# A change to a kernel

A Trainium2 kernel in raw Bass for eight cores. Each change is traced through the code before it is run; then its result is given, and at the end why.

## The inputs

From the reference program:

~~~python
D_MODEL = 1024
BATCH = 4
SEQ = 4096
DEPTH = 1
MEM_LEN = 256
EPS = 1e-6
CONV_WIDTH = CONV_HEADS = None
CONV_K = 3
CONV_GROUPS = 8
CONV_DIM = D_MODEL
GM_HEADS = 8
GM_HEAD_DIM = D_MODEL // GM_HEADS
GM_DIM = GM_HEADS * GM_HEAD_DIM
CHUNK = 128
MIX_DIM = CONV_DIM + GM_DIM
IN_DIM = 4 * CONV_DIM + 3 * GM_DIM
X_HEADS = 4
X_HEAD_DIM = D_MODEL // X_HEADS
kernel_name = "hybrid_shortconv_gmlp_memxattn_block"
def setup_inputs(seed: int = 0) -> dict:
    key = jax.random.key(seed)
    ks = jax.random.split(key, 20)
    f32 = jnp.float32
    L = DEPTH
    nrm = lambda k, shape, scale: jax.random.normal(k, shape, f32) * scale
    return {
        "x": nrm(ks[0], (BATCH, SEQ, D_MODEL), 1.0),
        "mem": nrm(ks[1], (BATCH, MEM_LEN, D_MODEL), 1.0),
        "norm_mix_g": 1.0 + nrm(ks[2], (L, D_MODEL), 0.02),
        "w_in": nrm(ks[3], (L, D_MODEL, IN_DIM), D_MODEL ** -0.5),
        "conv_w": nrm(ks[4], (L, CONV_K, CONV_DIM), CONV_K ** -0.5),
        "gm_ln_g": 1.0 + nrm(ks[5], (L, GM_DIM), 0.02),
        "gm_ln_b": nrm(ks[6], (L, GM_DIM), 0.02),
        "gm_ws": nrm(ks[7], (L, GM_HEADS, CHUNK, CHUNK), 0.5 * CHUNK ** -0.5),
        "gm_bs": 1.0 + nrm(ks[8], (L, GM_HEADS, CHUNK), 0.02),
        "w_out": nrm(ks[9], (L, MIX_DIM, D_MODEL), MIX_DIM ** -0.5),
        "norm_x_g": 1.0 + nrm(ks[10], (L, D_MODEL), 0.02),
        "norm_mem_g": 1.0 + nrm(ks[11], (L, D_MODEL), 0.02),
        "w_q": nrm(ks[12], (L, D_MODEL, D_MODEL), D_MODEL ** -0.5),
        "w_kv": nrm(ks[13], (L, D_MODEL, 2 * D_MODEL), D_MODEL ** -0.5),
        "w_xo": nrm(ks[14], (L, D_MODEL, D_MODEL), D_MODEL ** -0.5),
        "norm_final_g": 1.0 + nrm(ks[15], (D_MODEL,), 0.02),
    }
~~~

## The kernel

This version passes the check below. Parts that the changes do not touch are left out, as marked.

~~~python
import numpy as np
from contextlib import ExitStack
import concourse.bass as bass
import concourse.mybir as mybir
from concourse.bass_utils import run_bass_kernel_spmd
F32 = mybir.dt.float32
BF16 = mybir.dt.bfloat16
AF = mybir.ActivationFunctionType
ALU = mybir.AluOpType
EPS = 1e-6
NCORES = 8
TOK = 2048
NT = 16
D = 1024
NSLOT = 7
PF = 3
NXS = 13
STAGE = list(range(5, 16)) + [1, 2]
NX1 = 4
NS2 = 3
REGB = 35200
W_EL = 8192
class Arena:
    def __init__(self, base_ap, nelem):
        self.base = base_ap
        self.n = nelem
        self.off = 0
    def alloc(self, free_shape, dtype):
        n = int(np.prod(free_shape))
        nb = n * (2 if dtype == F32 else 1)
        nb = (nb + 15) // 16 * 16
        assert self.off + nb <= self.n, ("arena overflow", self.off, nb, self.n)
# ... lines 33 to 41 left out
        elif len(free_shape) == 4:
            ap = ap.rearrange("p (a b c d) -> p a b c d", a=free_shape[0], b=free_shape[1], c=free_shape[2])
        return ap
GROUPS = [(kind, j, tg) for tg in range(2) for j in range(2) for kind in ("gc", "xa")]
GROUPS += [(kind, 2, tg) for tg in range(2) for kind in ("gc", "xa")]
# ... lines 47 to 52 left out
    GROUPS += [(kind, _j, tg) for tg in range(4) for kind in ("za", "gb")]
FOLD = [("M", k, hp) for k in range(8) for hp in range(2)] + [("O", c, cg) for c in range(8) for cg in range(2)]
def zb_groups(j):
    return [g for tg in range(4) for g in (("zb", j, tg), FOLD[4 * j + tg])]
def v_groups(i):
    return [("v", i, tt) for tt in range(4)]
def u_groups(i):
    return [("u", 4 * (i // 4) + hh, i % 4) for hh in range(4)]
for _j in range(7):
    GROUPS += zb_groups(_j)
GROUPS += v_groups(0) + zb_groups(7) + v_groups(1)
for _i in range(6):
    GROUPS += u_groups(_i) + v_groups(_i + 2)
GROUPS += u_groups(6) + u_groups(7)
GNO = {g: n for n, g in enumerate(GROUPS)}
KNO = {}
for _k in ("gc", "xa", "za", "gb", "zb", "v", "u", "k", "vt", "M", "O"):
    for _n, _g in enumerate([g for g in GROUPS if g[0] == _k]):
        KNO[_g] = _n + 1
BLOCKS = [(kind, j) for j in range(3) for kind in ("gc", "xa")]
BLOCKS += [(kind, j) for j in range(3) for kind in ("za", "gb")]
for _j in range(3, 8):
    BLOCKS += [("gc", _j), ("xa", _j), ("za", _j), ("gb", _j)]
BLOCKS += [("zb", j) for j in range(8)]
BLOCKS += [("u", j) for j in range(8)]
BNO = {b: n for n, b in enumerate(BLOCKS)}
COL = {"gb": 0, "gc": 1024, "xa": 2048, "za": 3072, "u": 4096, "zb": 5120}
NORM = list(range(16)) + [17, 18]
NPOS = {i: n + 1 for n, i in enumerate(NORM)}
ON_ACT = [1, 2, 5, 9, 10, 13]
ON_DVE = [i for i in NORM if i not in ON_ACT]
def build_program():
    nc = bass.Bass("TRN2", target_bir_lowering=False)
    def din(name, shape):
        return nc.dram_tensor(name, list(shape), F32, kind="ExternalInput").ap()
    x_d = din("x", [TOK, D])
    xh_d = din("xh", [128, 16])
    mem_d = din("mem", [256, D])
    w_in_d = din("w_in", [48 * 128, D])
    w_v_d = din("w_v", [D, D])
    w_out_d = din("w_out", [2048, D])
    w_qt_d = din("w_qt", [D, D])
    w_kv_d = din("w_kv", [D, 2048])
    w_xo_d = din("w_xo", [D, D])
    gx_d = din("gx", [128, 8])
    gmem_d = din("gmem", [128, 8])
    gfin_d = din("gfin", [128, D])
    gmix_d = din("gmix", [1, D])
    gmix8_d = din("gmix8", [128, 8])
    convw_d = din("convw", [128, 24])
    lng_d = din("lng", [128, 8])
    lnb_d = din("lnb", [128, 8])
    ws_d = din("ws", [128, 1024])
    bsb_d = din("bsb", [128, 1024])
    tril_d = din("tril", [128, 128])
    ident_d = din("ident", [128, 128])
    out_d = nc.dram_tensor("out", [TOK, D], F32, kind="ExternalOutput").ap()
    w_v_v = w_v_d.rearrange("(k p) n -> p k n", p=128)
    w_out_v = w_out_d.rearrange("(k p) n -> p k n", p=128)
    w_qt_v = w_qt_d.rearrange("(k p) n -> p k n", p=128)
    w_kv_v = w_kv_d.rearrange("(k p) n -> p k n", p=128)
    w_xo_v = w_xo_d.rearrange("(k p) n -> p k n", p=128)
    with ExitStack() as es:
        def sb(name, shape, dt):
            return es.enter_context(nc.sbuf_tensor("sb_" + name, list(shape), dt))
        def sem(name):
            return es.enter_context(nc.semaphore("s_" + name))
        regA = sb("regA", [128, 16400], BF16)
        mixT = sb("mixT", [128, 16, 2048], BF16)
        wout = sb("wout", [128, 16, 1024], BF16)
        kT = sb("kT", [128, 8, 256], BF16)
        vT = sb("vT", [128, 8, 256], BF16)
        ident = sb("ident", [128, 128], BF16)
        onesb = sb("onesb", [128, 128], BF16)
        gx = sb("gx", [128, 8], F32)
        gmem = sb("gmem", [128, 8], F32)
        convw = sb("convw", [128, 24], F32)
        lng = sb("lng", [128, 8], F32)
        lnb = sb("lnb", [128, 8], F32)
        mhalf = sb("mhalf", [128, 4], F32)
        regB = sb("regB", [128, REGB], BF16)
        psf = [es.enter_context(nc.psum_tensor("ps%d" % b, [128, 512], F32)) for b in range(8)]
        psT = {b: psf[b][:, :].bitcast(BF16) for b in range(4, 8)}
        hT = regA[:, 0:16400].rearrange("p (k n) -> p k n", k=8)
        wkv = wout[:, :, :].rearrange("p j n -> p (j n)").rearrange("p (k n) -> p k n", k=8)
        wqt = wout[:, 0:8, :]
        wxo = wout[:, 8:16, :]
        wv = [wout[:, 4 * cg:4 * cg + 4, :].rearrange("p j n -> p (j n)").rearrange("p (k n) -> p k n", k=8)
              for cg in range(2)]
        vo = regB[:, 0:W_EL].rearrange("p (k n) -> p k n", k=8)
        ar = Arena(regB, REGB)
        ybuf = ar.alloc([2, 2050], BF16)
        gcs = ar.alloc([2, 512], BF16)
        gch = ar.alloc([16], BF16)
        ccv = ar.alloc([2, 512], BF16)
        gbc = ar.alloc([2, 512], BF16)
        gbs = ar.alloc([2, 512], BF16)
        mT = ar.alloc([8, 256], BF16)
        assert ar.off >= W_EL, ar.off
        x1_off = ar.off
        hn = ar.alloc([4, 1024], BF16)
        sqj = ar.alloc([2, 1024], BF16)
        gmixb = ar.alloc([1024], F32)
        wsb = ar.alloc([8, 128], BF16)
        trilb = ar.alloc([128], BF16)
        late_end = ar.off
        wblk = ar.alloc([NSLOT, 8, 128], BF16)
        gv0 = ar.alloc([4, 512], BF16)
        nmr = ar.alloc([2, 16], F32)
        spt = ar.alloc([2, 512], BF16)
# ... lines 163 to 175 left out
        ss = ar.alloc([19], F32)
        rs = ar.alloc([19], F32)
        tms = ar.alloc([19], F32)
        Rb = ar.alloc([8, 128], F32)
# ... lines 180 to 198 left out
        PT = ar.alloc([2, 8, 128], BF16)
# ... lines 200 to 214 left out
        LASTP = ((0, 512), (512, 768), (768, 1024))
        def xst(i):
            return mixT[:, STAGE[i % NXS if i < 16 else i - 14], :].bitcast(F32)
        def yrow(j):
            if j == 2:
                return mixT[:, 3:5, :].rearrange("p j n -> p (j n)")[:, 0:2050]
            return ybuf[:, j % 2, :]
        def haloat(j):
            return 4 * j if j < 3 else 0
        def tbank(i):
            return psT[4 + i % 4]
        def dst_of(i):
            if i < 16:
                return hT, 2 + i * 128, 0, 128
            return mT, (i - 17) * 128, 0, 128
        s_ident, s_grow, s_gmem, s_gx = sem("ident"), sem("grow"), sem("gmem"), sem("gx")
        s_convw, s_lng, s_lnb, s_bsb = sem("convw"), sem("lng"), sem("lnb"), sem("bsb")
        s_wsb, s_tril, s_gfin = sem("wsb"), sem("tril"), sem("gfin")
        s_x = {i: sem("x%d" % i) for i in NORM}
        s_wb = [sem("wb%d" % n) for n in range(NSLOT)]
        s_wkv = [sem("wkv%d" % n) for n in range(4)]
        s_wout = [sem("wout%d" % n) for n in range(4)]
        s_wqt, s_wxo = sem("wqt"), sem("wxo")
        s_wv = [sem("wv%d" % n) for n in range(2)]
        s_x1 = [sem("x1_%d" % n) for n in range(NX1)]
        s_st = [sem("st%d" % n) for n in range(NX1)]
        s_xh, s_gmix8 = sem("xh"), sem("gmix8")
        s_const, s_idb, s_gp, s_gmixb = sem("const"), sem("idb"), sem("gp"), sem("gmixb")
        s_sd, s_rsm = sem("sd"), sem("rsm")
        s_hq, s_hs, s_hm, s_hd = sem("hq"), sem("hs"), sem("hm"), sem("hd")
        s_hr, s_hg, s_hh = sem("hr"), sem("hg"), sem("hh")
        s_sq, s_tms, s_rs, s_hn, s_T = sem("sq"), sem("tms"), sem("rs"), sem("hn"), sem("T")
        s_hTa, s_hTd = sem("hTa"), sem("hTd")
        s_mm = sem("mm")
        s_of = {k: sem("ev_" + k) for k in ("gc", "xa", "za", "gb", "zb", "v", "u", "k", "vt", "M", "O")}
        s_halo, s_gch, s_yh = sem("halo"), sem("gch"), sem("yh")
        s_cv, s_gbc, s_a = sem("cv"), sem("gbc"), sem("a")
        s_wsm, s_wsT, s_wct, s_wsum, s_rb = sem("wsm"), sem("wsT"), sem("wct"), sem("wsum"), sem("rb")
        s_st4, s_mv, s_t4, s_r4, s_p4, s_n4 = sem("st4"), sem("mv"), sem("t4"), sem("r4"), sem("p4"), sem("n4")
        s_ab, s_sp, s_spt, s_bu, s_b = sem("ab"), sem("sp"), sem("spt"), sem("bu"), sem("b")
        s_s1, s_xa1, s_sqa, s_tma, s_rsa = sem("s1"), sem("xa1"), sem("sqa"), sem("tma"), sem("rsa")
        s_xb, s_nT, s_tb, s_sc, s_mx, s_nb = sem("xb"), sem("nT"), sem("tb"), sem("sc"), sem("mx"), sem("nb")
        s_E, s_rd, s_P, s_PT, s_pt, s_xo = sem("E"), sem("rd"), sem("P"), sem("PT"), sem("pt"), sem("xo")
        s_dx, s_dp = [sem("dx0"), sem("dx1")], [sem("dp0"), sem("dp1")]
        s_xa2, s_sqb, s_tmb, s_rsb, s_fin = sem("xa2"), sem("sqb"), sem("tmb"), sem("rsb"), sem("fin")
        s_table, s_d13, s_r13 = sem("table"), sem("d13"), sem("r13")
        s_q14, s_d14, s_r14, s_g14, s_f14 = sem("q14"), sem("d14"), sem("r14"), sem("g14"), sem("f14")
        s_q15, s_t15, s_d15, s_r15, s_g15, s_f15 = sem("q15"), sem("t15"), sem("d15"), sem("r15"), sem("g15"), sem("f15")
        def back_of(i):
            return (s_hTa, ON_ACT.index(i) + 1) if i in ON_ACT else (s_hTd, ON_DVE.index(i) + 1)
        def n_act(upto):
            return len([i for i in ON_ACT if i in upto])
        def n_dve(upto):
            return len([i for i in ON_DVE if i in upto])
        def ringno(j, tg):
            return 4 * j + tg
        def pairno(j, tg):
            return KNO["gc", j, tg] - 1
        def haloes(j):
            return max(1, j - 1)
        def head(m):
            return 4 * (m // 16) + m % 4, m // 4 % 4
        S1B, SCB, OUTB, XTB, PTB = (6, 7), (0, 1), (2, 3), 4, 5
        SPB = (3, 4, 5)
        def pe_transpose(e, i):
            e.wait_ge(s_hn, NPOS[i])
            before = [t for t in NORM[:NPOS[i] - 1] if t % 4 == i % 4]
            if before:
                gone, val = back_of(before[-1])
                e.wait_ge(gone, val)
            pT = tbank(i)
            for kc in range(8):
                ins = e.transpose(out=pT[:, kc * 128:(kc + 1) * 128], in_=hn[:, i % 4, kc * 128:(kc + 1) * 128],
                                  identity=ident[:])
            ins.then_inc(s_T, 1)
        def pe_bank(e, g):
            n = GNO[g]
            if n >= 3:
                was = GROUPS[n - 3]
                e.wait_ge(s_of[was[0]], KNO[was])
            return psf[n % 3]
        def pe_group(e, kind, j, tg):
            bi = BNO[kind, j]
            slot = bi % NSLOT
            if tg == 0:
                e.wait_ge(s_wb[slot], 16 * (bi // NSLOT + 1))
            ps = pe_bank(e, (kind, j, tg))
            for k in range(8):
                ins = e.matmul(out=ps[:, :], lhsT=wblk[:, slot, k, :], rhs=hT[:, k, 2 + tg * 512:2 + (tg + 1) * 512],
                               start=(k == 0), stop=(k == 7))
            ins.then_inc(s_mm, 1)
        def pe_piece(e, kind, j, tg, tt):
            bi = BNO[kind, j]
            slot = bi % NSLOT
            if tt == 0:
                if tg == 0:
                    e.wait_ge(s_wb[slot], 16 * (bi // NSLOT + 1))
                pe_bank(e, (kind, j, tg))
            there, val = back_of(4 * tg + tt)
            e.wait_ge(there, val)
            ps = psf[GNO[kind, j, tg] % 3]
            lo = 2 + (4 * tg + tt) * 128
            for k in range(8):
                ins = e.matmul(out=ps[:, tt * 128:(tt + 1) * 128], lhsT=wblk[:, slot, k, :], rhs=hT[:, k, lo:lo + 128],
                               start=(k == 0), stop=(k == 7))
            if tt == 3:
                ins.then_inc(s_mm, 1)
        def pe_hsum(e):
            e.wait_ge(s_const, 5)
            e.wait_ge(s_hs, 1)
            e.matmul(out=psf[3][:, 16:18], lhsT=ones32, rhs=hsum[:], start=True, stop=True).then_inc(s_hm, 1)
        def pe_fill(e, n):
            for _ in range(n):
                e.matmul(out=psf[3][:, :], lhsT=onesb[:], rhs=onesw, start=True, stop=True)
        def pe_halo(e, j):
            if j == 0:
                e.wait_ge(s_hh, 1)
            if j >= 3:
                e.wait_ge(s_gch, haloes(j - 1))
            c = haloat(j)
            for kind, off in (("gc", c), ("xa", c + 2)):
                slot = BNO[kind, j] % NSLOT
                for k in range(8):
                    ins = e.matmul(out=psf[3][:, off:off + 2], lhsT=wblk[:, slot, k, :], rhs=hT[:, k, 0:2],
                                   start=(k == 0), stop=(k == 7))
            if j >= 2:
                ins.then_inc(s_halo, 1)
        def pe_kv(e):
            e.wait_ge(s_hTd, len(ON_DVE))
            for n in range(16):
                kind, c = ("k", n) if n < 8 else ("vt", n - 8)
                if n % 4 == 0:
                    e.wait_ge(s_wkv[n // 4], 16)
                ps = pe_bank(e, (kind, c, 0))
                for k in range(8):
                    ins = e.matmul(out=ps[:, 0:256], lhsT=wkv[:, k, n * 128:(n + 1) * 128], rhs=mT[:, k, :],
                                   start=(k == 0), stop=(k == 7))
                ins.then_inc(s_mm, 1)
        def pe_fold(e, g):
            kind, a, b = g
            ps = pe_bank(e, g)
            if kind == "M":
# ... lines 357 to 359 left out
                for hh in range(2):
                    h = 2 * b + hh
                    for kk in range(2):
                        ins = e.matmul(out=ps[:, hh * 256:(hh + 1) * 256], lhsT=wqt[:, 2 * h + kk, a * 128:(a + 1) * 128],
                                       rhs=kT[:, 2 * h + kk, :], start=(kk == 0), stop=(kk == 1))
            else:
                if (a, b) == (0, 0):
                    e.wait_ge(s_wxo, 16)
# ... lines 368 to 373 left out
        def pe_v(e, i):
            cg, tg = divmod(i, 4)
            if tg == 0:
                e.wait_ge(s_wv[cg], 16)
            for tt in range(4):
                ps = pe_bank(e, ("v", i, tt))
                lo = 2 + (4 * tg + tt) * 128
                for k in range(8):
                    ins = e.matmul(out=ps[:, :], lhsT=hT[:, k, lo:lo + 128], rhs=wv[cg][:, k, :],
                                   start=(k == 0), stop=(k == 7))
                ins.then_inc(s_mm, 1)
        def pe_sp(e, m):
            i, hh = divmod(m, 4)
            j, tg = head(m)
            e.wait_ge(s_ab, 16 * i + 12 + hh + 1)
            if m == 0:
                e.wait_ge(s_rb, 8)
            if m >= 3:
                e.wait_ge(s_spt, m - 2)
            for ck in range(4):
                ins = e.matmul(out=psf[SPB[m % 3]][:, ck * 128:(ck + 1) * 128],
                               lhsT=gv[i % 2][:, ck, hh * 128:(hh + 1) * 128], rhs=WcT[:, j, :], start=True, stop=True)
            ins.then_inc(s_sp, 1)
        def pe_s1(e, t, cg):
            if t >= 1:
                e.wait_ge(s_xa1, 2 * (t - 1) + cg + 1)
            if t % 4 == 0 and cg == 0:
                e.wait_ge(s_b, 4 * (4 + t // 4) + 4)
            for n, jc in enumerate((8, 9, 10, 11, 12, 13, 14, 15, 0, 1, 2, 3, 4, 5, 6, 7)):
                if t == 0 and cg == 0 and jc % 4 == 0:
                    e.wait_ge(s_wout[jc // 4], 16)
                ins = e.matmul(out=psf[S1B[cg]][:, :], lhsT=mixT[:, jc, t * 128:(t + 1) * 128],
                               rhs=wout[:, jc, cg * 512:(cg + 1) * 512], start=(n == 0), stop=(n == 15))
            ins.then_inc(s_s1, 1)
        def pe_xT(e, t):
            e.wait_ge(s_xb, t + 1)
            e.wait_ge(s_spt, 32)
            for kc in range(8):
                ins = e.transpose(out=psT[4][:, kc * 128:(kc + 1) * 128], in_=x1b[:, t % 2, kc * 128:(kc + 1) * 128],
                                  identity=ident[:])
            ins.then_inc(s_nT, 1)
        def pe_scores(e, t, b):
            if b == 0 and t < 15:
                e.wait_ge(s_dx[t % 2], 16 * (t // 2 + 1))
            if b == 0 and t == 15:
                e.wait_ge(s_tb, 1)
            if t == 0:
                e.wait_ge(s_of["u"], 32)
                e.wait_ge(s_of["v"], 32)
            else:
                e.wait_ge(s_E, 4 * (t - 1) + 2 * b + 2)
            for k in range(8):
                ins = e.matmul(out=psf[SCB[b]][:, :], lhsT=x1T[:, t % 2, k, :], rhs=km[:, k, b * 512:(b + 1) * 512],
                               start=(k == 0), stop=(k == 7))
            ins.then_inc(s_sc, 1)
        def pe_PT(e, t):
            e.wait_ge(s_P, 4 * t + 4)
            if t == 15:
                e.wait_ge(s_pt, 1)
            for c in range(8):
                ins = e.transpose(out=psT[5][:, c * 128:(c + 1) * 128], in_=Pb[:, t % 2, c * 128:(c + 1) * 128],
                                  identity=ident[:])
            ins.then_inc(s_PT, 1)
        def pe_out(e, t, cg):
            if cg == 0 and t < 14:
                e.wait_ge(s_dp[t % 2], 16 * (t // 2 + 1))
            if cg == 0 and t >= 14:
                e.wait_ge(s_pt, t - 13)
            if t >= 1:
                e.wait_ge(s_xa2, 2 * (t - 1) + cg + 1)
            for c in range(8):
                ins = e.matmul(out=psf[OUTB[cg]][:, :], lhsT=PT[:, t % 2, c, :], rhs=vo[:, c, cg * 512:(cg + 1) * 512],
                               start=(c == 0), stop=(c == 7))
            ins.then_inc(s_xo, 1)
        def pe_out_part(e, part):
            bank = (OUTB[1], SCB[0])[part - 1]
            lo, hi = LASTP[part]
            if part == 1:
                e.wait_ge(s_xa2, 30)
            else:
                e.wait_ge(s_E, 64)
            for c in range(8):
                ins = e.matmul(out=psf[bank][:, 0:hi - lo], lhsT=PT[:, 1, c, :], rhs=vo[:, c, lo:hi],
                               start=(c == 0), stop=(c == 7))
            ins.then_inc(s_xo, 1)
# ... lines 459 to 489 left out
        def pe_prog(e):
            e.wait_ge(s_const, 5)
            e.wait_ge(s_grow, 16)
            for cg in range(2):
                e.matmul(out=psf[cg][:, :], lhsT=ones32[0:1, :], rhs=grow[0:1, cg * 512:(cg + 1) * 512],
                         start=True, stop=True).then_inc(s_gp, 1)
            e.wait_ge(s_gmixb, 2)
# ... lines 497 to 557 left out
            for j in range(3, 8):
# ... lines 559 to 565 left out
                if j == 4:
                    e.wait_ge(s_wsm, 1)
                    for h in range(8):
                        ins = e.transpose(out=psT[4][:, h * 128:(h + 1) * 128], in_=wsb[:, h, :], identity=ident[:])
                    ins.then_inc(s_wsT, 1)
                if j == 5:
                    e.wait_ge(s_wct, 1)
                    for h in range(8):
                        ins = e.matmul(out=psf[6 + h // 4][:, (h % 4) * 128:(h % 4 + 1) * 128], lhsT=onesb[:],
                                       rhs=WcT[:, h, :], start=True, stop=True)
                    ins.then_inc(s_wsum, 1)
# ... lines 577 to 598 left out
            pe_sp(e, 30)
            e.wait_ge(s_a, 32)
            pe_s1(e, 0, 0)
            pe_sp(e, 31)
            e.wait_ge(s_of["O"], 16)
            pe_s1(e, 0, 1)
            pe_attention(e)
        def act_square(e, i):
            n = NPOS[i]
            e.wait_ge(s_x[i], 16)
            if n >= 3:
                e.wait_ge(s_sq, n - 1)
            e.activation(out=sqj[:, n % 2, :], in_=xst(i), func=AF.Square,
                         accum_out=ss[:, n - 1:n]).then_inc(s_sq, 1)
            if i < 16:
                e.wait_ge(s_sq, n + 1)
                e.activation(out=tms[:, n - 1:n], in_=ss[:, n - 1:n], func=AF.Sqrt, scale=1.0 / D,
                             bias=epsb[:, :]).then_inc(s_sd, 1)
        def act_hsquare(e):
            e.wait_ge(s_xh, 16)
            e.activation(out=sqh, in_=xh, func=AF.Square).then_inc(s_hq, 1)
        def act_hroot(e):
            e.wait_ge(s_hm, 1)
            e.activation(out=hroot[:], in_=psf[3][:, 16:18], func=AF.Sqrt, scale=1.0 / D,
                         bias=epsb[:, :]).then_inc(s_hd, 1)
        def act_back(e, i):
            dst, lo, src, n = dst_of(i)
            e.wait_ge(s_T, NPOS[i])
            pv = tbank(i).rearrange("p (k t) -> p k t", k=8)
            e.activation(out=dst[:, :, lo:lo + n], in_=pv[:, :, src:src + n], func=AF.Copy).then_inc(s_hTa, 1)
        def act_evict(e, g, out, func, width=512):
            n = GNO[g]
            e.wait_ge(s_mm, n + 1)
            e.activation(out=out, in_=psf[n % 3][:, 0:width], func=func).then_inc(s_of[g[0]], 1)
        def act_gc(e, j, tg):
            s = pairno(j, tg)
            if s >= 2:
                e.wait_ge(s_of["xa"], s - 1)
            act_evict(e, ("gc", j, tg), gcs[:, s % 2, :], AF.Copy)
        def act_halo(e, j):
            e.wait_ge(s_halo, haloes(j))
            if j >= 3:
                e.wait_ge(s_yh, j)
            n = 12 if j < 3 else 4
            e.activation(out=gch[:, 0:n], in_=psf[3][:, 0:n], func=AF.Copy).then_inc(s_gch, 1)
        def act_gb(e, j, tg):
            s = ringno(j, tg)
            if s >= 2:
                e.wait_ge(s_gbc, s - 1)
            act_evict(e, ("gb", j, tg), gbs[:, tg % 2, :], AF.Copy)
        def act_v(e, i, tt):
            if i >= 2 and tt == 0:
                e.wait_ge(s_sp, 4 * (i - 2) + 4)
            act_evict(e, ("v", i, tt), gv[i % 2][:, tt, :], AF.Gelu_apprx_tanh)
        def act_u(e, m):
            if m >= 4:
                e.wait_ge(s_bu, m - 3)
            act_evict(e, ("u",) + head(m), gub[:, m % 4, :], AF.Gelu_apprx_tanh)
        def act_norm(e, i, lo, hi):
            for q in range(lo, hi):
                tt, hh = divmod(q, 4)
                if q == lo or q == 8:
                    e.wait_ge(s_n4, 2 * i + q // 8 + 1)
                piece = gv[i % 2][:, tt, hh * 128:(hh + 1) * 128]
                e.activation(out=piece, in_=piece, func=AF.Identity, scale=rs4[:, i % 2, q:q + 1],
                             bias=nmr[:, i % 2, q:q + 1]).then_inc(s_ab, 1)
        def act_sqa(e, t):
            e.wait_ge(s_xa1, 2 * t + 2)
            if t == 15:
                e.wait_ge(s_sqa, t)
            elif t >= 3:
                e.wait_ge(s_sqb, t - 2)
            elif t > 0:
                e.wait_ge(s_sqa, t)
            e.activation(out=sq2, in_=x1[:, t % NX1, :], func=AF.Square,
                         accum_out=ssa[:, t % NS2:t % NS2 + 1]).then_inc(s_sqa, 1)
        def act_sqb(e, t):
            e.wait_ge(s_xa2, 2 * t + 2)
            e.wait_ge(s_sqa, t + 3 if t < 12 else NT)
            if t > 12:
                e.wait_ge(s_sqb, t)
            e.activation(out=sq2, in_=x1[:, t % NX1, :], func=AF.Square,
                         accum_out=ssb[:, t % NS2:t % NS2 + 1]).then_inc(s_sqb, 1)
        def act_exp(e, t):
            for h in range(4):
                if h % 2 == 0:
                    e.wait_ge(s_nb, 2 * t + h // 2 + 1)
                if t >= 2 and h == 0:
                    e.wait_ge(s_dp[t % 2], 16 * (t // 2))
                e.activation(out=Pb[:, t % 2, h * 256:(h + 1) * 256],
                             in_=psf[SCB[h // 2]][:, (h % 2) * 256:(h % 2 + 1) * 256], func=AF.Exp,
                             scale=rsa[:, t % NS2:t % NS2 + 1], bias=nmx[:, t % 2, h:h + 1],
                             accum_out=den[:, t % 2, h:h + 1]).then_inc(s_E, 1)
        def act_PT(e, t):
            e.wait_ge(s_PT, t - 13)
            e.wait_ge(s_xo, 2 * (t - 1))
            e.activation(out=PT[:, t % 2, :, :].rearrange("p c t -> p (c t)"), in_=psT[5][:, :],
                         func=AF.Copy).then_inc(s_pt, 1)
        def act_end(e):
            xl, xm = 14 % NX1, 15 % NX1
            e.wait_ge(s_sqb, 14)
            e.activation(out=d13[:], in_=ssb[:, 13 % NS2:13 % NS2 + 1], func=AF.Sqrt, scale=1.0 / D,
                         bias=epsb[:, :]).then_inc(s_d13, 1)
            e.wait_ge(s_xa2, 30)
            e.activation(out=sq2, in_=x1[:, xl, :], func=AF.Square, accum_out=q14[:]).then_inc(s_q14, 1)
            e.wait_ge(s_q14, 1)
            e.activation(out=d14[:], in_=q14[:], func=AF.Sqrt, scale=1.0 / D, bias=epsb[:, :]).then_inc(s_d14, 1)
            for part, (lo, hi) in enumerate(LASTP):
                e.wait_ge(s_xa2, 31 + part)
                e.activation(out=sq2[:, lo:hi], in_=x1[:, xm, lo:hi], func=AF.Square, scale=1.0 / 32,
                             accum_out=q15[:, part:part + 1]).then_inc(s_q15, 1)
            e.wait_ge(s_q15, 3)
            e.wait_ge(s_t15, 2)
            e.activation(out=d15[:], in_=q15[:, 2:3], func=AF.Sqrt, bias=t15[:, 1:2]).then_inc(s_d15, 1)
            e.wait_ge(s_r14, 1)
            e.wait_ge(s_g14, 2)
            e.activation(out=x1[:, xl, :], in_=xg14, func=AF.Copy, scale=r14[:]).then_inc(s_f14, 1)
            e.wait_ge(s_f14, 1)
            e.dma_start(out=out_d[14 * 128:15 * 128, :], in_=x1[:, xl, :]).then_inc(s_st[xl], 16)
        def act_attention(e):
# ... lines 719 to 728 left out
            act_exp(e, 15)
            e.activation(out=troot[:], in_=epsb[:, :], func=AF.Sqrt).then_inc(s_table, 1)
            act_PT(e, 15)
            act_sqb(e, 13)
            act_end(e)
        def act_prog(e):
            e.wait_ge(s_const, 5)
            e.activation(out=sqj[:, 1, 0:1], in_=epsb[:, :], func=AF.Sqrt).then_inc(s_sq, 1)
            e.wait_ge(s_sq, 1)
        def act_main(e):
# ... lines 739 to 772 left out
            for j in range(3):
                act_gc(e, j, 3)
            e.wait_ge(s_hn, n_act(range(16)) + n_dve(range(16)))
            e.wait_ge(s_sq, 17)
            for j in range(3):
# ... lines 778 to 783 left out
            for j in range(3, 8):
                if j == 4:
                    for c in range(8):
                        act_evict(e, ("k", c, 0), kT[:, c, :], AF.Copy, width=256)
                    for c in range(8):
                        act_evict(e, ("vt", c, 0), vT[:, c, :], AF.Copy, width=256)
                for tg in range(4):
                    act_gc(e, j, tg)
                    if tg == 0:
                        act_halo(e, j)
                if j == 3:
                    e.wait_ge(s_cv, 36)
                    e.wait_ge(s_hn, len(NORM))
                    e.wait_ge(s_sq, len(NORM) + 1)
                if j == 4:
                    e.wait_ge(s_wsT, 1)
                    e.activation(out=WcT.rearrange("p h t -> p (h t)"), in_=psT[4][:, :], func=AF.Copy).then_inc(s_wct, 1)
                for tg in range(4):
                    act_evict(e, ("za", j, tg), mixT[:, j, tg * 512:(tg + 1) * 512], AF.Silu)
# ... lines 803 to 815 left out
                for hh in range(4):
                    act_u(e, 4 * i + hh)
                    act_norm(e, i + 1, 2 * hh, 2 * hh + 2)
                for tt in range(4):
                    act_v(e, i + 2, tt)
                    act_norm(e, i + 1, 8 + 2 * tt, 10 + 2 * tt)
            for hh in range(4):
                act_u(e, 24 + hh)
                act_norm(e, 7, 3 * hh, 3 * hh + 3)
            act_u(e, 28)
            act_norm(e, 7, 12, 14)
            act_u(e, 29)
            act_norm(e, 7, 14, 16)
            act_u(e, 30)
            act_u(e, 31)
            act_attention(e)
        def dve_hn(e, i):
            n = NPOS[i]
            if n == 1:
                e.wait_ge(s_gmixb, 2)
            before = [t for t in NORM[:n - 1] if t % 4 == i % 4]
            if i < 16:
                e.wait_ge(s_sd, n)
                e.reciprocal(out=rs[:, n - 1:n], in_=tms[:, n - 1:n]).then_inc(s_rs, 1)
                e.wait_ge(s_rs, n)
                if before:
                    e.wait_ge(s_T, NPOS[before[-1]])
                ins = e.scalar_tensor_tensor(out=hn[:, i % 4, :], in0=xst(i), scalar=rs[:, n - 1:n], in1=gmixb,
                                             op0=ALU.mult, op1=ALU.mult)
            else:
                e.wait_ge(s_rsm, i - 16)
                e.wait_ge(s_T, NPOS[before[-1]])
                ins = e.tensor_scalar(out=hn[:, i % 4, :], in0=xst(i), scalar1=rs[:, n - 1:n], scalar2=None, op0=ALU.mult)
            ins.then_inc(s_hn, 1)
        def dve_hsum(e):
            e.wait_ge(s_gmix8, 16)
            e.wait_ge(s_hq, 1)
            e.tensor_tensor(out=xhg, in0=xh, in1=gmix8[:, :].unsqueeze(2).broadcast_to([128, 8, 2]),
                            op=ALU.mult).then_inc(s_hg, 1)
            e.tensor_reduce(out=hsum[:], in_=sqh.rearrange("p k t -> p t k"), op=ALU.add,
                            axis=mybir.AxisListType.X).then_inc(s_hs, 1)
        def dve_hnorm(e):
            e.wait_ge(s_hd, 1)
            e.reciprocal(out=hrs[:], in_=hroot[:]).then_inc(s_hr, 1)
            e.wait_ge(s_hr, 1)
            e.wait_ge(s_hg, 1)
            e.tensor_tensor(out=hT[:, :, 0:2], in0=xhg, in1=hrs[:, :].unsqueeze(1).broadcast_to([128, 8, 2]),
                            op=ALU.mult).then_inc(s_hh, 1)
        def dve_back(e, i):
            dst, lo, src, n = dst_of(i)
            e.wait_ge(s_T, NPOS[i])
            pv = tbank(i).rearrange("p (k t) -> p k t", k=8)
            if i < 16:
                ins = e.tensor_copy(out=dst[:, :, lo:lo + n], in_=pv[:, :, src:src + n])
            else:
                ins = e.tensor_tensor(out=dst[:, :, lo:lo + n], in0=pv[:, :, src:src + n],
                                      in1=gmem[:, :].unsqueeze(2).broadcast_to([128, 8, n]), op=ALU.mult)
            ins.then_inc(s_hTd, 1)
        def dve_y(e, j, tg):
            n = GNO["xa", j, tg]
            s = pairno(j, tg)
            e.wait_ge(s_of["gc"], s + 1)
            e.wait_ge(s_mm, n + 1)
            if j >= 3 and tg == 0:
                e.wait_ge(s_cv, 12 * (j - 1))
            e.tensor_tensor(out=yrow(j)[:, 2 + tg * 512:2 + (tg + 1) * 512], in0=psf[n % 3][:, :],
                            in1=gcs[:, s % 2, :], op=ALU.mult).then_inc(s_of["xa"], 1)
        def dve_yh(e, j):
            e.wait_ge(s_gch, haloes(j))
            c = haloat(j)
            e.tensor_tensor(out=yrow(j)[:, 0:2], in0=gch[:, c:c + 2], in1=gch[:, c + 2:c + 4], op=ALU.mult).then_inc(s_yh, 1)
        def dve_conv(e, j, tg):
            s = ringno(j, tg)
            p2 = tg % 2
            y = yrow(j)
            if s == 0:
                e.wait_ge(s_convw, 16)
            e.wait_ge(s_of["xa"], pairno(j, tg) + 1)
            e.wait_ge(s_yh, j + 1)
# ... lines 895 to 908 left out
        def dve_fold(e, g):
# ... lines 910 to 916 left out
            if kind == "M":
                ins = e.tensor_scalar(out=km[:, a, b * 512:(b + 1) * 512], in0=psf[n % 3][:, :], scalar1=gx[:, a:a + 1],
                                      scalar2=None, op0=ALU.mult)
            else:
                ins = e.tensor_copy(out=vo[:, a, b * 512:(b + 1) * 512], in_=psf[n % 3][:, :])
            ins.then_inc(s_of[kind], 1)
        def dve_sp(e, m):
# ... lines 924 to 928 left out
            e.scalar_tensor_tensor(out=spt[:, m % 2, :].rearrange("p (c t) -> p c t", c=4),
                                   in0=psf[SPB[m % 3]][:, :].rearrange("p (c t) -> p c t", c=4), scalar=lng[:, j:j + 1],
                                   in1=Rb[:, j, :].unsqueeze(1).broadcast_to([128, 4, 128]),
                                   op0=ALU.mult, op1=ALU.add).then_inc(s_spt, 1)
# ... lines 933 to 935 left out
        def dve_stats(e, i, tt):
            par = i % 2
            e.wait_ge(s_of["v"], 4 * i + tt + 1)
            if i >= 2 and tt == 0:
                e.wait_ge(s_mv, 16 * (i - 1))
                e.wait_ge(s_n4, 2 * (i - 1))
            for hh in range(4):
                e.bn_stats(out=stt[:, par, 4 * tt + hh, :],
                           in_=gv[par][:, tt, hh * 128:(hh + 1) * 128]).then_inc(s_st4, 1)
            e.wait_ge(s_st4, 16 * i + 4 * tt + 4)
            for hh in range(4):
                e.bn_aggr(out=mvv[:, par, 4 * tt + hh, :], in_=stt[:, par, 4 * tt + hh, :]).then_inc(s_mv, 1)
        def dve_add1(e, t, cg):
            if cg == 0:
                e.wait_ge(s_x1[t % NX1], 16 * (t // NX1 + 1))
            e.wait_ge(s_s1, 2 * t + cg + 1)
            e.tensor_tensor(out=x1[:, t % NX1, cg * 512:(cg + 1) * 512], in0=psf[S1B[cg]][:, :],
                            in1=x1[:, t % NX1, cg * 512:(cg + 1) * 512], op=ALU.add).then_inc(s_xa1, 1)
        def dve_cast(e, t):
            e.wait_ge(s_xa1, 2 * t + 2)
            if t >= 2:
                e.wait_ge(s_dx[t % 2], 16 * (t // 2))
            e.tensor_copy(out=x1b[:, t % 2, :], in_=x1[:, t % NX1, :]).then_inc(s_xb, 1)
        def dve_xT(e, t):
            e.wait_ge(s_nT, 1)
            e.wait_ge(s_sc, 2 * (t - 1))
            e.tensor_copy(out=x1T[:, t % 2, :, :].rearrange("p k t -> p (k t)"), in_=psT[4][:, :]).then_inc(s_tb, 1)
        def dve_max(e, t, b):
            e.wait_ge(s_sc, 2 * t + b + 1)
            e.tensor_reduce(out=smx[:, t % 2, 2 * b:2 * b + 2],
                            in_=psf[SCB[b]][:, :].rearrange("p (h m) -> p h m", h=2), op=ALU.max,
                            axis=mybir.AxisListType.X).then_inc(s_mx, 1)
            e.wait_ge(s_mx, 2 * t + b + 1)
            if b == 0:
                e.wait_ge(s_rsa, t + 1)
            e.tensor_scalar(out=nmx[:, t % 2, 2 * b:2 * b + 2], in0=smx[:, t % 2, 2 * b:2 * b + 2],
                            scalar1=rsa[:, t % NS2:t % NS2 + 1], scalar2=-1.0, op0=ALU.mult,
                            op1=ALU.mult).then_inc(s_nb, 1)
        def dve_share(e, t):
            for b in range(2):
                e.wait_ge(s_E, 4 * t + 2 * b + 2)
                e.reciprocal(out=rden[:, t % 2, 2 * b:2 * b + 2], in_=den[:, t % 2, 2 * b:2 * b + 2]).then_inc(s_rd, 1)
                e.wait_ge(s_rd, 2 * t + b + 1)
                for h in (2 * b, 2 * b + 1):
                    e.tensor_scalar(out=Pb[:, t % 2, h * 256:(h + 1) * 256], in0=Pb[:, t % 2, h * 256:(h + 1) * 256],
                                    scalar1=rden[:, t % 2, h:h + 1], scalar2=None, op0=ALU.mult).then_inc(s_P, 1)
        def dve_add2(e, t, cg):
            e.wait_ge(s_xo, 2 * t + cg + 1)
            e.tensor_tensor(out=x1[:, t % NX1, cg * 512:(cg + 1) * 512], in0=psf[OUTB[cg]][:, :],
                            in1=x1[:, t % NX1, cg * 512:(cg + 1) * 512], op=ALU.add).then_inc(s_xa2, 1)
        def dve_fin(e, t):
            if t == 0:
                e.wait_ge(s_gfin, 16)
            e.wait_ge(s_rsb, t + 1)
            e.scalar_tensor_tensor(out=x1[:, t % NX1, :], in0=x1[:, t % NX1, :], scalar=rsb[:, t % NS2:t % NS2 + 1],
                                   in1=gfin, op0=ALU.mult, op1=ALU.mult).then_inc(s_fin, 1)
        def dve_gain14(e, cg):
            lo, hi = cg * 512, (cg + 1) * 512
            if cg == 0:
                e.wait_ge(s_sc, 32)
            e.wait_ge(s_xa2, 29 + cg)
            e.tensor_tensor(out=xg14[:, lo:hi], in0=x1[:, 14 % NX1, lo:hi], in1=gfin[:, lo:hi],
                            op=ALU.mult).then_inc(s_g14, 1)
        def dve_add_part(e, part):
            lo, hi = LASTP[part]
            bank = (OUTB[0], OUTB[1], SCB[0])[part]
            e.wait_ge(s_xo, 31 + part)
            e.tensor_tensor(out=x1[:, 15 % NX1, lo:hi], in0=psf[bank][:, 0:hi - lo], in1=x1[:, 15 % NX1, lo:hi],
                            op=ALU.add).then_inc(s_xa2, 1)
# ... lines 1005 to 1062 left out
        def dve_prog(e):
            e.wait_ge(s_ident, 16)
            e.tensor_copy(out=ident[:], in_=ident32).then_inc(s_idb, 1)
            for cg in range(2):
                e.wait_ge(s_gp, cg + 1)
                e.tensor_copy(out=gmixb[:, cg * 512:(cg + 1) * 512], in_=psf[cg][:, :]).then_inc(s_gmixb, 1)
            dve_hn(e, 0)
            dve_hn(e, 1)
# ... lines 1071 to 1155 left out
        def pool_rs(e, i):
            n = NPOS[i]
            e.wait_ge(s_sq, n + 1)
            e.tensor_scalar(out=tms[:, n - 1:n], in0=ss[:, n - 1:n], scalar1=1.0 / D, scalar2=EPS, op0=ALU.mult,
                            op1=ALU.add).then_inc(s_tms, 1)
            e.wait_ge(s_tms, i - 16)
            e.tensor_tensor(out=rs[:, n - 1:n], in0=tms[:, n - 1:n], in1=mhalf[:, 0:1], op=ALU.pow).then_inc(s_rsm, 1)
        def pool_blocks(e, lo, hi):
            for bi in range(lo, min(hi, len(BLOCKS))):
                slot = bi % NSLOT
# ... lines 1166 to 1175 left out
        def pool_mix(e, j, tg):
            s = ringno(j, tg)
            mix = mixT[:, j, tg * 512:(tg + 1) * 512]
            e.wait_ge(s_gbc, s + 1)
            e.wait_ge(s_of["za"], s + 1)
            e.tensor_tensor(out=mix, in0=mix, in1=gbc[:, tg % 2, :], op=ALU.mult).then_inc(s_a, 1)
# ... lines 1182 to 1198 left out
        def pool_u(e, m):
            j, tg = head(m)
            mix = mixT[:, 8 + j, tg * 512:(tg + 1) * 512]
            e.wait_ge(s_of["u"], m + 1)
            e.tensor_tensor(out=mix, in0=mix, in1=gub[:, m % 4, :], op=ALU.mult).then_inc(s_bu, 1)
        def pool_wout(e, g):
            e.dma_start(out=wout[:, 4 * g:4 * g + 4, :], in_=w_out_v[:, 4 * g:4 * g + 4, :]).then_inc(s_wout[g], 16)
        def pool_rsa(e, t):
            sl = t % NS2
            e.wait_ge(s_sqa, t + 1)
            if t >= 3:
                e.wait_ge(s_E, 4 * (t - 2))
            e.tensor_scalar(out=tma[:, sl:sl + 1], in0=ssa[:, sl:sl + 1], scalar1=256.0 / D, scalar2=256.0 * EPS,
                            op0=ALU.mult, op1=ALU.add).then_inc(s_tma, 1)
            e.wait_ge(s_tma, t + 1)
            e.tensor_tensor(out=rsa[:, sl:sl + 1], in0=tma[:, sl:sl + 1], in1=mhalf[:, 0:1],
                            op=ALU.pow).then_inc(s_rsa, 1)
        def pool_rsb(e, t):
            sl = t % NS2
            e.wait_ge(s_sqb, t + 1)
            if t >= 3:
                e.wait_ge(s_fin, t - 2)
            e.tensor_scalar(out=tmb[:, sl:sl + 1], in0=ssb[:, sl:sl + 1], scalar1=1.0 / D, scalar2=EPS, op0=ALU.mult,
                            op1=ALU.add).then_inc(s_tmb, 1)
            e.wait_ge(s_tmb, t + 1)
            e.tensor_tensor(out=rsb[:, sl:sl + 1], in0=tmb[:, sl:sl + 1], in1=mhalf[:, 0:1],
                            op=ALU.pow).then_inc(s_rsb, 1)
# ... lines 1226 to 1301 left out
        def sp_x(e, i):
            if i < 16:
                if i >= 4:
                    e.wait_ge(s_x[i - 2 if i < 8 else i - 3], 16)
                if i >= NXS:
                    e.wait_ge(s_hn, NPOS[i - NXS])
                e.dma_start(out=xst(i), in_=x_d[i * 128:(i + 1) * 128, :]).then_inc(s_x[i], 16)
            else:
                e.wait_ge(s_hn, NPOS[i - 14])
                e.dma_start(out=xst(i), in_=mem_d[(i - 17) * 128:(i - 16) * 128, :]).then_inc(s_x[i], 16)
        def sp_x1(e, t):
            xl = t % NX1
            if t >= NX1:
                e.wait_ge(s_st[xl], 16 * (t // NX1))
            e.dma_start(out=x1[:, xl, :], in_=x_d[t * 128:(t + 1) * 128, :]).then_inc(s_x1[xl], 16)
        def sp_store(e, t):
            xl = t % NX1
            e.wait_ge(s_fin, t + 1)
            e.dma_start(out=out_d[t * 128:(t + 1) * 128, :], in_=x1[:, xl, :]).then_inc(s_st[xl], 16)
        def sp_xT(e, t):
            e.wait_ge(s_xb, t + 1)
            if t >= 2:
                e.wait_ge(s_sc, 2 * (t - 1))
            e.dma_start_transpose(out=x1T[:, t % 2, :, :], in_=x1b[:, t % 2, :]).then_inc(s_dx[t % 2], 16)
        def sp_PT(e, t):
            e.wait_ge(s_P, 4 * t + 4)
            if t >= 2:
                e.wait_ge(s_xo, 2 * (t - 1))
            e.dma_start_transpose(out=PT[:, t % 2, :, :], in_=Pb[:, t % 2, :]).then_inc(s_dp[t % 2], 16)
# ... lines 1331 to 1371 left out
            def _(e):
                pe_prog(e)
            @block.scalar
            def _(e):
                act_prog(e)
                act_main(e)
            @block.vector
            def _(e):
                dve_prog(e)
            @block.gpsimd
            def _(e):
                pool_prog(e)
            @block.sync
            def _(e):
                sp_prog(e)
    return nc
_CACHE = {}
# ... lines 1389 to 1428 left out
def kernel(**inputs):
    in_maps = _prep_inputs(inputs)
    if "nc" not in _CACHE:
        _CACHE["nc"] = build_program()
    nc = _CACHE["nc"]
    res = run_bass_kernel_spmd(nc, in_maps, core_ids=list(range(NCORES)))
    out = np.empty((4, 4096, D), dtype=np.float32)
    for c in range(NCORES):
        b, half = divmod(c, 2)
        out[b, half * TOK:(half + 1) * TOK] = np.asarray(res.results[c]["out"], dtype=np.float32)
    return out
~~~

## The check

Each version is built for the chip and then run in the instruction-level simulator with its race detector on. The run must end, and the outputs must be finite and agree with the reference within bounds. A version can fail by a data race, a semaphore race, a deadlock, NaN or inf, wrong values, a read of memory that it has not written, or a refusal by the build. The simulator fills memory that was never written with NaN and refuses most reads of bytes that still belong to an earlier tile. The race detector takes semaphore waits and drains, with what follows from them, as order. Queue order serves between TensorE's matmuls and transposes, except in the row-tile case below; on another engine it does not order a compute instruction's write after an earlier compute instruction's read, whatever the distance. It also counts as data races, when nothing orders them, two engines on one PSUM bank and 32-partition quadrant, reads included; two matmuls from different row tiles of one tiling mode into one bank and quadrant; and two Pool instructions in which different Q7 cores both read or both write the same 16 partitions, the cores being counted from each operand's start partition. A wait on an engine's compute instruction covers its earlier compute instructions. Most reads of SBUF or PSUM bytes last written under another tensor's name are refused, padding included.

## Change 1, to the kernel above

~~~diff
--- before.py
+++ after.py
@@ -77,6 +77,7 @@
 BLOCKS += [("u", j) for j in range(8)]
 BNO = {b: n for n, b in enumerate(BLOCKS)}
 COL = {"gb": 0, "gc": 1024, "xa": 2048, "za": 3072, "u": 4096, "zb": 5120}
+HALVED = [4, 5, 6, 7]
 NORM = list(range(16)) + [17, 18]
 NPOS = {i: n + 1 for n, i in enumerate(NORM)}
 ON_ACT = [1, 2, 5, 9, 10, 13]
@@ -245,6 +246,7 @@
         s_hr, s_hg, s_hh = sem("hr"), sem("hg"), sem("hh")
         s_sq, s_tms, s_rs, s_hn, s_T = sem("sq"), sem("tms"), sem("rs"), sem("hn"), sem("T")
         s_hTa, s_hTd = sem("hTa"), sem("hTd")
+        s_hnh, s_Th, s_backh = sem("hnh"), sem("Th"), sem("backh")
         s_mm = sem("mm")
         s_of = {k: sem("ev_" + k) for k in ("gc", "xa", "za", "gb", "zb", "v", "u", "k", "vt", "M", "O")}
         s_halo, s_gch, s_yh = sem("halo"), sem("gch"), sem("yh")
@@ -277,13 +279,19 @@
         S1B, SCB, OUTB, XTB, PTB = (6, 7), (0, 1), (2, 3), 4, 5
         SPB = (3, 4, 5)
         def pe_transpose(e, i):
-            e.wait_ge(s_hn, NPOS[i])
+            if i in HALVED:
+                e.wait_ge(s_hnh, HALVED.index(i) + 1)
+            else:
+                e.wait_ge(s_hn, NPOS[i])
             before = [t for t in NORM[:NPOS[i] - 1] if t % 4 == i % 4]
             if before:
                 gone, val = back_of(before[-1])
                 e.wait_ge(gone, val)
             pT = tbank(i)
             for kc in range(8):
+                if i in HALVED and kc == 4:
+                    ins.then_inc(s_Th, 1)
+                    e.wait_ge(s_hn, NPOS[i])
                 ins = e.transpose(out=pT[:, kc * 128:(kc + 1) * 128], in_=hn[:, i % 4, kc * 128:(kc + 1) * 128],
                                   identity=ident[:])
             ins.then_inc(s_T, 1)
@@ -310,11 +318,17 @@
                 if tg == 0:
                     e.wait_ge(s_wb[slot], 16 * (bi // NSLOT + 1))
                 pe_bank(e, (kind, j, tg))
-            there, val = back_of(4 * tg + tt)
-            e.wait_ge(there, val)
+            i = 4 * tg + tt
+            there, val = back_of(i)
+            if i in HALVED:
+                e.wait_ge(s_backh, HALVED.index(i) + 1)
+            else:
+                e.wait_ge(there, val)
             ps = psf[GNO[kind, j, tg] % 3]
-            lo = 2 + (4 * tg + tt) * 128
+            lo = 2 + i * 128
             for k in range(8):
+                if i in HALVED and k == 4:
+                    e.wait_ge(there, val)
                 ins = e.matmul(out=ps[:, tt * 128:(tt + 1) * 128], lhsT=wblk[:, slot, k, :], rhs=hT[:, k, lo:lo + 128],
                                start=(k == 0), stop=(k == 7))
             if tt == 3:
@@ -623,8 +637,14 @@
                          bias=epsb[:, :]).then_inc(s_hd, 1)
         def act_back(e, i):
             dst, lo, src, n = dst_of(i)
+            pv = tbank(i).rearrange("p (k t) -> p k t", k=8)
+            if i in HALVED:
+                e.wait_ge(s_Th, HALVED.index(i) + 1)
+                e.activation(out=dst[:, 0:4, lo:lo + n], in_=pv[:, 0:4, src:src + n], func=AF.Copy).then_inc(s_backh, 1)
+                e.wait_ge(s_T, NPOS[i])
+                e.activation(out=dst[:, 4:8, lo:lo + n], in_=pv[:, 4:8, src:src + n], func=AF.Copy).then_inc(s_hTa, 1)
+                return
             e.wait_ge(s_T, NPOS[i])
-            pv = tbank(i).rearrange("p (k t) -> p k t", k=8)
             e.activation(out=dst[:, :, lo:lo + n], in_=pv[:, :, src:src + n], func=AF.Copy).then_inc(s_hTa, 1)
         def act_evict(e, g, out, func, width=512):
             n = GNO[g]
@@ -840,8 +860,13 @@
                 e.wait_ge(s_rs, n)
                 if before:
                     e.wait_ge(s_T, NPOS[before[-1]])
-                ins = e.scalar_tensor_tensor(out=hn[:, i % 4, :], in0=xst(i), scalar=rs[:, n - 1:n], in1=gmixb,
-                                             op0=ALU.mult, op1=ALU.mult)
+                lo = 0
+                if i in HALVED:
+                    lo = 512
+                    e.scalar_tensor_tensor(out=hn[:, i % 4, 0:512], in0=xst(i)[:, 0:512], scalar=rs[:, n - 1:n],
+                                           in1=gmixb[:, 0:512], op0=ALU.mult, op1=ALU.mult).then_inc(s_hnh, 1)
+                ins = e.scalar_tensor_tensor(out=hn[:, i % 4, lo:1024], in0=xst(i)[:, lo:1024], scalar=rs[:, n - 1:n],
+                                             in1=gmixb[:, lo:1024], op0=ALU.mult, op1=ALU.mult)
             else:
                 e.wait_ge(s_rsm, i - 16)
                 e.wait_ge(s_T, NPOS[before[-1]])
@@ -863,8 +888,14 @@
                             op=ALU.mult).then_inc(s_hh, 1)
         def dve_back(e, i):
             dst, lo, src, n = dst_of(i)
+            pv = tbank(i).rearrange("p (k t) -> p k t", k=8)
+            if i in HALVED:
+                e.wait_ge(s_Th, HALVED.index(i) + 1)
+                e.tensor_copy(out=dst[:, 0:4, lo:lo + n], in_=pv[:, 0:4, src:src + n]).then_inc(s_backh, 1)
+                e.wait_ge(s_T, NPOS[i])
+                e.tensor_copy(out=dst[:, 4:8, lo:lo + n], in_=pv[:, 4:8, src:src + n]).then_inc(s_hTd, 1)
+                return
             e.wait_ge(s_T, NPOS[i])
-            pv = tbank(i).rearrange("p (k t) -> p k t", k=8)
             if i < 16:
                 ins = e.tensor_copy(out=dst[:, :, lo:lo + n], in_=pv[:, :, src:src + n])
             else:
~~~

### Trace

1. The diff, in order.
 - `HALVED = [4, 5, 6, 7]`: a new list of four token tiles.
 - New semaphores `s_hnh`, `s_Th`, `s_backh`.
 - `pe_transpose`: for a halved tile it waits `s_hnh` first. At `kc == 4` it raises `s_Th` on the fourth transpose and then waits `s_hn`. Touches `hn[:, i % 4]` and bank `4 + i % 4`.
 - `pe_piece`: for a halved tile it waits `s_backh` before k 0 to 3 and the old back semaphore before k 4 to 7. Touches `hT` and banks 0 to 2.
 - `act_back` and `dve_back`: two evictions each, first chunks 0 to 3 (`s_backh`), then 4 to 7 (`s_hTa` or `s_hTd`).
 - `dve_hn`: two `scalar_tensor_tensor` writes, columns 0 to 511 (`s_hnh`) and 512 to 1023 (`s_hn`).

2. `dve_hn`, the tile numbers. `NPOS` of tiles 4, 5, 6, 7 is 5, 6, 7, 8. Is each half written before it is read? The first half raises `s_hnh` to 1, 2, 3, 4, and the PE waits `HALVED.index(i) + 1`, the same values. DVE is the only printed incrementer of `s_hnh`. The second half carries `s_hn`, and the PE waits `NPOS[i]` before kc 4, whose columns start at 512. The wait on `s_T` for the previous tile of the slot (tiles 0 to 3) stands before both writes. Both instructions are elementwise, all operands being in SBUF with matching 512 widths, and `gmixb` and `rs` were already read here. This hunk holds.

3. `pe_transpose`, the signal. At kc 4, `ins` is still the transpose of kc 3, so `ins.then_inc(s_Th, 1)` marks the end of the first four. After the loop `ins` is kc 7 and carries `s_T`. The counts are 1 to 4 on `s_Th` and unchanged on `s_T`. Only PE raises `s_Th`. The wait for the bank's previous eviction stays in front of kc 0. For tile 4 that is tile 0, in `ON_DVE`, thus `s_hTd >= 1`.

4. Bank geometry. `psT[b]` is a 2 KiB bank seen as 1024 bf16. Chunk kc occupies bytes 256·kc to 256·kc + 255, so kc 0 to 3 and kc 4 to 7 lie in the same bank, on all 128 partitions. For tile 4 that is bank 4, for 5 bank 5, for 6 bank 6, for 7 bank 7. `tbank(i)` has a single bank for both halves.

5. Can the first-half eviction meet the second-half transposes in that bank? Tile 4, on DVE:
 - PE finishes kc 3 and `s_Th` becomes 1.
 - PE then waits only `e.wait_ge(s_hn, NPOS[i])`, that is `s_hn >= 5`, and writes kc 4 to 7 into bank 4.
 - DVE, after `e.wait_ge(s_Th, HALVED.index(i) + 1)`, that is 1, runs `tensor_copy(... in_=pv[:, 0:4, ...])`, a read of bank 4.
 - DVE's `s_T` wait comes after this read, not before it.
 Ordering the read ahead of the writes would need a PE wait on `s_backh` between kc 3 and kc 4, and the hunk has none. Could `s_hn >= 5` give it by implication? That increment is on the second `scalar_tensor_tensor` of `dve_hn(e, 4)`. If DVE issued `dve_back(4)` before `dve_hn(4)`, DVE would stop inside `dve_back(4)` at `s_Th >= 1`, which needs kc 0 to 3, which need the `s_hnh` increment of that very `dve_hn(4)`. So `dve_hn(4)` precedes `dve_back(4)` in any program that ends, and its semaphore says nothing of the later read. Ordering the writes ahead of the read would need a DVE wait on `s_T` or on a later PE increment, and `dve_back` has neither before the read. The pair is unordered both ways.

6. The columns are disjoint, but that does not help: the Trainium skill's PSUM page states that a TensorE write and a VectorE or ScalarE access to one bank and 32-partition quadrant collide whatever the address, and the check counts it as a data race. Tile 4 already meets it. Tile 5 has the same shape with ACT reading bank 5, and tiles 6 and 7 repeat it with DVE in banks 6 and 7.

7. `s_backh`: who raises it? Tiles 4, 6 and 7 are in `ON_DVE`, tile 5 in `ON_ACT`. The PE waits 1, 2, 3, 4 by tile index. Can the wait for tile 5, value 2, be met by other increments? DVE can raise for tile 4 and then for tile 6 once `s_Th >= 3`; ACT raises for tile 5 after `s_Th >= 2`. No printed line orders ACT's increment before DVE's for tile 6. So the wait can pass with chunks 0 to 3 of tile 5 not in `hT`, if the piece for tile 5 is issued late enough. That is a second defect, a semaphore race, dependent on the order in `pe_prog`, which is partly left out.

8. `pe_piece` for tile 4 (tg 1, tt 0): k 0 to 3 after `s_backh >= 1`, k 4 to 7 after `s_hTd` reaches `ON_DVE.index(4) + 1` = 3 (tiles 0, 3, 4). The accumulation stays open across the wait, and PE is in order, so nothing else enters that bank region between. Chunk indices match what the halves wrote. This part closes.

9. `s_hTa` and `s_hTd` counts: one increment per tile remains, on the later half, and same-engine completion covers the first half. The early `return` skips only the old single copy. Tiles 17 and 18 are not in `HALVED`. For deadlock, the added waits follow the old data flow: `s_hnh` before `s_hn`, `s_Th` before `s_T`. The left-out `dve_prog` must place `dve_hn` before `dve_back`, as it had to before.

10. Weighing: the bank conflict stands for tile 4, the first halved tile, with no ordering line anywhere in the printed path, and it recurs for 5, 6 and 7. The shared `s_backh` is a real but later fault, since its ambiguity begins at tile 5's wait and tile 6's increment. The forecast is a data race by a PSUM bank conflict, PE transposes of kc 4 to 7 against DVE's copy of chunks 0 to 3 in bank 4, with the semaphore race as the next candidate.

Verdict before the run: it fails with a data race (chance of passing: 4 in 100).

### Result

The version failed with a data race.

~~~text
PsumBankConflict: PSUM bank conflict (core 0): DVE READ(ps4) and the earlier PE WRITE(ps4) both use PSUM bank 4, partitions 0-31, and nothing orders them: the earlier instruction is PE instruction #130 and engine DVE is only synchronized with PE instructions through #126.
Prior Instruction I-197 :  PE Matmult out=[dt.bfloat16@ps4_set+896:[[1024, 128], [1, 128]]] in=[dt.bfloat16@sb_ident_set:[[128, 128], [1, 128]], dt.bfloat16@sb_regB_set+11168:[[35200, 128], [1, 128]]] start_tensor_calc=True stop_tensor_calc=True is_transpose=True tile_size=(128, 128) tile_position=(0, 0)  update:S[s_T]++1
Current Instruction I-5447 : DVE TensorCopy out=[dt.bfloat16@sb_regA_set+514:[[16400, 128], [2050, 4], [1, 128]]] in=[dt.bfloat16@ps4_set:[[1024, 128], [1, 512]]]  update:S[s_backh]++1
~~~

## Trying a fix

Steps 5 and 6 found it: offset +896 is kc 7 of tile 4, PE instruction #130; DVE's `s_Th` wait reaches #126, kc 3. The first-half copy needs `s_T`, which adds no PE wait. Step 7's shared `s_backh` needs one semaphore per evicting engine.

~~~diff
--- before.py
+++ after.py
@@ -247,5 +247,5 @@
         s_sq, s_tms, s_rs, s_hn, s_T = sem("sq"), sem("tms"), sem("rs"), sem("hn"), sem("T")
         s_hTa, s_hTd = sem("hTa"), sem("hTd")
-        s_hnh, s_Th, s_backh = sem("hnh"), sem("Th"), sem("backh")
+        s_hnh, s_backha, s_backhd = sem("hnh"), sem("backha"), sem("backhd")
         s_mm = sem("mm")
         s_of = {k: sem("ev_" + k) for k in ("gc", "xa", "za", "gb", "zb", "v", "u", "k", "vt", "M", "O")}
@@ -265,4 +265,7 @@
         def back_of(i):
             return (s_hTa, ON_ACT.index(i) + 1) if i in ON_ACT else (s_hTd, ON_DVE.index(i) + 1)
+        def halfback_of(i):
+            gone, mine = (s_backha, ON_ACT) if i in ON_ACT else (s_backhd, ON_DVE)
+            return gone, len([t for t in HALVED if t in mine and t <= i])
         def n_act(upto):
             return len([i for i in ON_ACT if i in upto])
@@ -291,5 +294,4 @@
             for kc in range(8):
                 if i in HALVED and kc == 4:
-                    ins.then_inc(s_Th, 1)
                     e.wait_ge(s_hn, NPOS[i])
                 ins = e.transpose(out=pT[:, kc * 128:(kc + 1) * 128], in_=hn[:, i % 4, kc * 128:(kc + 1) * 128],
@@ -322,5 +324,5 @@
             there, val = back_of(i)
             if i in HALVED:
-                e.wait_ge(s_backh, HALVED.index(i) + 1)
+                e.wait_ge(*halfback_of(i))
             else:
                 e.wait_ge(there, val)
@@ -640,7 +642,6 @@
             pv = tbank(i).rearrange("p (k t) -> p k t", k=8)
             if i in HALVED:
-                e.wait_ge(s_Th, HALVED.index(i) + 1)
-                e.activation(out=dst[:, 0:4, lo:lo + n], in_=pv[:, 0:4, src:src + n], func=AF.Copy).then_inc(s_backh, 1)
                 e.wait_ge(s_T, NPOS[i])
+                e.activation(out=dst[:, 0:4, lo:lo + n], in_=pv[:, 0:4, src:src + n], func=AF.Copy).then_inc(s_backha, 1)
                 e.activation(out=dst[:, 4:8, lo:lo + n], in_=pv[:, 4:8, src:src + n], func=AF.Copy).then_inc(s_hTa, 1)
                 return
@@ -891,7 +892,6 @@
             pv = tbank(i).rearrange("p (k t) -> p k t", k=8)
             if i in HALVED:
-                e.wait_ge(s_Th, HALVED.index(i) + 1)
-                e.tensor_copy(out=dst[:, 0:4, lo:lo + n], in_=pv[:, 0:4, src:src + n]).then_inc(s_backh, 1)
                 e.wait_ge(s_T, NPOS[i])
+                e.tensor_copy(out=dst[:, 0:4, lo:lo + n], in_=pv[:, 0:4, src:src + n]).then_inc(s_backhd, 1)
                 e.tensor_copy(out=dst[:, 4:8, lo:lo + n], in_=pv[:, 4:8, src:src + n]).then_inc(s_hTd, 1)
                 return
~~~

Each evictor now starts after kc 7, as in the passing kernel, so bank 4 and its peers are ordered and no new cycle of waits arises. Normalisation, transposes, evictions and matmuls stay split; only the overlap inside one bank goes. DVE counts tiles 4, 6, 7 as 1, 2, 3 and ACT counts tile 5 as 1. The semaphore total is unchanged. The remaining risk is the left-out issue order. Chance of passing: 92 in 100.

The patched version passed the check.

The run confirms that waiting on `s_T` before the first-half copies orders them after kc 7; the patched version was not run on a chip. It cures the conflict and keeps the split normalisation, transposes, evictions and matmuls. It gives up the overlap of the first-half copy with kc 4 to 7. The separate `s_backha` and `s_backhd` were not tested alone, so the need for them is not proven.

## Why change 1 failed

The deciding rule is in the check and in the Trainium skill's PSUM page: a TensorE write and another engine's read of one bank and 32-partition quadrant need an order even where their columns are disjoint. Before the change each eviction waited for `s_T` and so came after all eight transposes. On a chip the results would be harmed if the accesses overlap in time: that page measured `PSUM_COLLISION`, with wrong reads. This kernel on a chip: not run.

The trace in hindsight. Steps 4 to 6 decided it, and they hold.

Step 7 is not settled by either run. It says, rightly for the printed code, "No printed line orders ACT's increment before DVE's for tile 6" and calls this "a semaphore race". But DVE's increment for tile 6 comes after `s_Th` reaches 3, which `pe_transpose(6)` brings about. If `pe_prog` issues tile 5's piece before that transpose, the increment is ordered after PE's wait, and the value is unambiguous. With the piece after the transpose, the failing version could take DVE's increment for ACT's. That order is left out, so step 7's "a second defect" and step 10's "a real but later fault" go further than the printed lines. Step 10 also says that the "ambiguity begins at tile 5's wait", but tile 4's wait for 1 is open in the same way: if `pe_transpose(5)` is issued before tile 4's piece, no printed line keeps ACT's increment for tile 5 from meeting it before DVE's for tile 4. The patched version counts each evicting engine on its own semaphore and does not depend on that order here.

To carry over. When an eviction is split so that it starts before the producing engine has finished the tile, check whether the remaining TensorE writes go to the same PSUM bank and quadrant as the early read. If they do, disjoint columns do not separate them, and waits must order the read against those writes.
